# A change to a kernel

A Trainium2 kernel in Tile. Each change is traced through the code before it is run; then its result is given, and at the end why.

## The inputs

From the reference program:

~~~python
D_MODEL = 1024
BATCH = 1
SEQ = 256
DEPTH = 2
RET_HEADS = 4
RET_DK = 64
RET_DV = 128
RET_CHUNK = 128
ROPE_BASE = 10000.0
POOL_GROUPS = 4
POOL_DIM = 128
POOL_WINDOWS = (2, 4, 8, 16)
GDN_HEADS = 4
GDN_DK = 128
GDN_DV = 128
GDN_CONV = 4
GDN_CHUNK = 64
BRANCH_W = 512
N_BRANCH = 3
MOE_GROUPS = 4
MOE_EXPERTS_PER_GROUP = 4
MOE_TOP_K = 2
MOE_HIDDEN = 512
N_EXPERTS = MOE_GROUPS * MOE_EXPERTS_PER_GROUP
DEEPNORM_ALPHA = (2 * DEPTH) ** 0.25
DEEPNORM_BETA = (8 * DEPTH) ** -0.25
LN_EPS = 1e-5
RMS_EPS = 1e-6
IN_SIZES = (RET_HEADS * RET_DK, RET_HEADS * RET_DK, RET_HEADS * RET_DV, RET_HEADS * RET_DV,
            POOL_GROUPS * POOL_DIM,
            GDN_HEADS * GDN_DK, GDN_HEADS * GDN_DK, GDN_HEADS * GDN_DV, GDN_HEADS * GDN_DV,
            GDN_HEADS, GDN_HEADS,
            N_BRANCH * D_MODEL)
IN_COLS = sum(IN_SIZES)
kernel_name = "hybrid_retention_pool_gdn_hiermoe_deepnorm"
~~~

The reference program's inputs, by name, type and shape:

~~~text
x: float32 [1, 256, 1024]
w_in: float32 [2, 1024, 7176]
pool_w: float32 [2, 4, 128, 128]
pool_scale: float32 [2, 512]
conv_w: float32 [2, 4, 1536]
A_log: float32 [2, 4]
dt_bias: float32 [2, 4]
gdn_norm_w: float32 [2, 128]
w_branch: float32 [2, 3, 512, 1024]
w_out: float32 [2, 1024, 1024]
ln1_g: float32 [2, 1024]
ln1_b: float32 [2, 1024]
router_coarse_w: float32 [2, 1024, 4]
router_coarse_b: float32 [2, 4]
router_fine_w: float32 [2, 1024, 16]
router_fine_b: float32 [2, 16]
w_gate: float32 [2, 16, 1024, 512]
w_up: float32 [2, 16, 1024, 512]
w_down: float32 [2, 16, 512, 1024]
ln2_g: float32 [2, 1024]
ln2_b: float32 [2, 1024]
~~~

## The kernel

This version passes the check below. Parts that the changes do not touch are left out, as marked.

~~~python
import math
from contextlib import ExitStack
import numpy as np
import concourse.bass as bass
import concourse.tile as tile
from concourse import mybir
from concourse._compat import with_exitstack
F32 = mybir.dt.float32
F32R = mybir.dt.float32r
I32 = mybir.dt.int32
BF16 = mybir.dt.bfloat16
AF = mybir.ActivationFunctionType
ALU = mybir.AluOpType
AX = mybir.AxisListType
ET = mybir.EngineType
PSUM = bass.MemoryType.PSUM
P = 128
T = 256
D = 1024
# ... lines 20 to 24 left out
SLOTS = 32
NE = 16
BIG = 1e30
COL = {"rqk": 0, "rv": 512, "rg": 1024, "pu": 1536, "gq": 2048, "gk": 2560, "gv": 3072, "gz": 3584,
       "ba": 4096, "gate": 4104}
GROUPS = (0, 2, 1, 3)
# ... lines 31 to 45 left out
def make_consts():
# ... lines 47 to 63 left out
    for w in WINDOWS:
        cnt = np.minimum(t + 1, w)
# ... lines 66 to 84 left out
def trunk(ctx: ExitStack, tc: tile.TileContext, x, w_in, pool_w, pool_scale, conv_w, A_log, dt_bias, gdn_norm_w,
# ... lines 86 to 89 left out
    cpool = ctx.enter_context(tc.tile_pool(name="cpool", bufs=1))
# ... lines 91 to 93 left out
    pg_ = ctx.enter_context(tc.tile_pool(name="pg", bufs=1, space=PSUM))
    uid = [0]
    def mk(shape, tag, dt=F32, bufs=1, pool_=None):
        uid[0] += 1
        return (pool_ or pool).tile(shape, dt, tag=tag, name=f"{tag}_{uid[0]}", bufs=bufs)
    def ps_a():
        return mk([P, 512], "a", bufs=4, pool_=pa)
    turn = [0]
    def ps_t():
        turn[0] += 1
        if turn[0] > 0 and turn[0] % 4 == 0:
            return mk([P, 512], "g", bufs=1, pool_=pg_)
        return mk([P, 512], "t", bufs=3, pool_=pt)
    def ps4():
        return ps_t().rearrange("p (h i) -> p h i", h=4)
    def ps2():
        return ps_t().rearrange("p (h i) -> p h i", h=2)
    def page(tag, dt=F32, bufs=1, n=1024):
        return mk([P, n], tag, dt, bufs)
    def h4(t):
        return t.rearrange("p (h i) -> p h i", h=4)
# ... lines 115 to 117 left out
        if name in dbg:
            nc.gpsimd.dma_start(dbg[name], ap)
    def small(tag, shape, dt=F32, bufs=1):
        return mk(shape, "s_" + tag, dt, bufs)
    xt = cpool.tile([P, 2, D], F32, name="xt")
    cst = cpool.tile([P, DENSE_0], F32, name="cst")
    for b in range(2):
        nc.sync.dma_start(xt[:, b, :], x[0, b * P:(b + 1) * P, :])
        if b == 0:
# ... lines 127 to 132 stand in the diff
            return cst[:, o:o + w]
        if o < DENSE_1:
            return Mb[8][:, o - DENSE_0:o - DENSE_0 + w]
        return Mb[9][:, o - DENSE_1:o - DENSE_1 + w]
    ident, lt, maskd, tri, ones = C("ident"), C("lt"), C("maskd"), C("tri"), C("ones")
    sel8, selr, sel4 = C("sel8"), C("selr"), C("sel4")
    mlev = C("mlev").rearrange("p (l i) -> p l i", l=6)
    iota = C("iota")
    band0 = C("band")[:, 0:1024].rearrange("p (g t) -> p g t", g=4)
    band1 = C("band")[:, 1024:1536].rearrange("p (g t) -> p g t", g=4)
    decay = C("decay").rearrange("p (h t) -> p h t", h=4)
    cosb = C("cos").rearrange("p (b f) -> p b f", b=2)
    sinb = C("sin").rearrange("p (b f) -> p b f", b=2)
# ... lines 146 to 158 left out
    ring = list(R)
    def unit(src, cond=None):
        r = ring.pop(0)
        ring.append(r)
        view = r.rearrange("p (a b) -> p a b", a=src.shape[1])
        if cond is None:
            nc.sync.dma_start(view, src)
        else:
            nc.sync.dma_start(view, src, cond=cond)
        return view
    def rows(ap2):
        return ap2.rearrange("(p k) c -> p k c", p=P)
    def kp(ap2):
        return ap2.rearrange("(k p) c -> p k c", p=P)
    last_pow = [None]
# ... lines 174 to 177 left out
        last_pow[0] = nc.gpsimd.tensor_tensor(r, ve, C("mhalf")[:, 0:n], op=ALU.pow)
        return r
    def layer_norm(b, halves, g_bc, b_bc):
# ... lines 181 to 196 left out
        if b == 0:
            s = slice(512, 1024)
            nc.scalar.activation(xt[:, b, s], halves[1], AF.Identity, bias=nmr, scale=r)
            nc.gpsimd.tensor_mul(xt[:, b, s], xt[:, b, s], g_bc[:, s])
            nc.gpsimd.tensor_add(xt[:, b, s], xt[:, b, s], b_bc[:, s])
    def bcast(t, src, n):
        nc.gpsimd.dma_start(t[:, 0:n], src.to_broadcast([P, n]))
        return t[:, 0:n]
    def transpose_rows(src, b, evac):
        s = src.rearrange("p (c k) -> p k c", k=8)
        for q in range(2):
            p = ps4()
            for j in range(4):
                nc.tensor.transpose(p[:, j, :], s[:, 4 * q + j, :], ident)
            evac(p, slice(4 * q, 4 * q + 4), slice(b * P, (b + 1) * P))
    def split_evac(hi, lo):
        def f(p, ks, ts_):
            nc.scalar.copy(hi[:, ks, ts_], p)
# ... lines 215 to 222 stand in the diff
        return wh, wl
    def mm3(acc, hi, lo, wh, wl, first, last):
        nc.tensor.matmul(acc, hi, wh, start=first, stop=False)
        nc.tensor.matmul(acc, lo, wh, start=False, stop=False)
        nc.tensor.matmul(acc, hi, wl, start=False, stop=last)
    def mh(t):
        return t[:, None, :].to_broadcast([P, 4, P])
    def flat(v):
# ... lines 231 to 238 stand in the diff
            acc = [ps_a(), ps_a()]
            for hf in range(2):
                u = unit(rows(w_in[l])[:, 4 * hf:4 * hf + 4, c0:c0 + 512])
                for q in range(2):
                    wh, wl = split_w(flat(u[:, 2 * q:2 * q + 2, :]))
                    for kk in range(2):
                        k = 4 * hf + 2 * q + kk
                        s = slice(kk * 512, kk * 512 + 512)
                        for b in range(2):
                            mm3(acc[b], xh[:, k, tbs[b]], xl[:, k, tbs[b]], wh[:, s], wl[:, s], k == 0, k == 7)
# ... lines 249 to 255 stand in the diff
                load_prep()
            if ci == 2:
                nc.sync.dma_start(Mb[8][:, 0:DENSE_1 - DENSE_0], consts[:, DENSE_0:DENSE_1])
                nc.sync.dma_start(Mb[9][:, 0:CONST_W - DENSE_1], consts[:, DENSE_1:CONST_W])
            for hp in range(2):
                p = ps2()
                for hh in range(2):
                    h = 2 * hp + hh
                    for b in range(2):
                        nc.tensor.transpose(p[:, hh, tbs[b]], tok[:, b, h * P:(h + 1) * P], ident)
                for hh in range(2):
                    h = 2 * hp + hh
# ... lines 268 to 279 left out
        def sm(tag, shape=None):
# ... lines 281 to 320 left out
        for s, src in ((0, K), (1, Q)):
# ... lines 322 to 330 left out
        for hh in range(2):
# ... lines 332 to 341 left out
        brk, rqs = sm("brk"), sm("rqs")
# ... lines 343 to 350 left out
        pg = ps_t()[:, 0:8]
        nc.tensor.matmul(pg, lt, g.rearrange("p b h -> p (b h)"), start=True, stop=True)
        nc.vector.tensor_copy(gp.rearrange("p b h -> p (b h)"), pg)
        for b in range(2):
            gb = ps4()
# ... lines 356 to 408 left out
        for lev in range(1, 6):
            for b in range(2):
                ul = h4(page("ul", bufs=2, n=512))
# ... lines 412 to 415 left out
                zs = h4(page("zs", bufs=2, n=512))
# ... lines 417 to 440 left out
        for b in range(2):
            po = ps4()
            vn = h4(page("ul", bufs=2, n=512))
            for c in range(2):
# ... lines 445 to 466 left out
                else:
                    last = 64 * c + 63
                    for h in range(4):
                        nc.vector.scalar_tensor_tensor(Sst[:, h, :], Sst[:, h, :], E[:, b, h, last:last + 1],
                                                       p[:, h, :], op0=ALU.mult, op1=ALU.add)
            junk = page("t2", bufs=2, n=512)
            for h in range(4):
                nc.scalar.activation(GO[:, b, h, :], po[:, h, :], AF.Identity, scale=rqs[:, b, h:h + 1])
                nc.scalar.activation(junk[:, 0:P], GO[:, b, h, :], AF.Square, accum_out=oss[:, b, h:h + 1])
        nc.vector.tensor_scalar_mul(oss, oss, 1.0 / P)
        orr = rstd_of(oss.rearrange("p b h -> p (b h)"), 8, RMS_EPS, "orr")
        orr = orr.rearrange("p (b h) -> p b h", b=2)
        dump(f"gdn_o{l}", GO)
        mixed = [None, None]
        def new_y():
            return mk([P, 4, T], "yh", F32R), mk([P, 4, T], "yl", F32R)
        def lift(r, yh, yl):
# ... lines 484 to 490 stand in the diff
                    nc.scalar.activation(gates[b][:, half * 512:half * 512 + 512], acc[b], AF.Sigmoid)
            acc = [[ps_a(), ps_a()], [ps_a(), ps_a()]]
            us = [unit(kp(w_branch[l, r])[:, 2 * hf:2 * hf + 2, :]) for hf in range(2)]
            for half in range(2):
                s = slice(half * 512, half * 512 + 512)
                ws = [split_w(u[:, :, s], 512) for u in us]
                order = [(k, b) for k in range(2) for b in range(2)] + [(k, b) for b in range(2) for k in (2, 3)]
                for k, b in order:
                    wh, wl = ws[k // 2]
                    c = slice(k % 2 * 512, k % 2 * 512 + 512)
                    mm3(acc[b][half], yh[:, k, tbs[b]], yl[:, k, tbs[b]], wh[:, c], wl[:, c], k == 0, k == 3)
                for b in range(2):
                    if first:
                        nc.vector.tensor_tensor(mixed[b][:, s], acc[b][half], gates[b][:, s], op=ALU.mult)
                    else:
                        nc.vector.tensor_tensor(gates[b][:, s], acc[b][half], gates[b][:, s], op=ALU.mult)
                        (nc.gpsimd if r == 0 else nc.vector).tensor_add(mixed[b][:, s], mixed[b][:, s], gates[b][:, s])
        def transpose_y(src, b, yh, yl):
            p = ps4()
            for h in range(4):
                nc.tensor.transpose(p[:, h, :], src[:, h, :], ident)
# ... lines 512 to 518 stand in the diff
        rv = bh4(Mb[7][:, 0:1024])
        for b in range(2):
            nc.scalar.copy(rv[:, b], h4(acc[b]))
        rot = Mb[6][:, 0:1024].rearrange("p (b c) -> p b c", b=2)
        qkT = Mb[6][:, 1024:2048].rearrange("p (j t) -> p j t", j=4)
        for b in range(2):
            src = rtok[:, b, :].rearrange("p (h s f) -> p h s f", h=8, s=2)
            dst = rot[:, b, :].rearrange("p (h s f) -> p h s f", h=8, s=2)
            xc = page("t2", bufs=2, n=512).rearrange("p (h s f) -> p h s f", h=8, s=2)
            xs = page("t2", bufs=2, n=512).rearrange("p (h s f) -> p h s f", h=8, s=2)
            nc.gpsimd.tensor_mul(xc, src, cosb[:, b, None, None, :].to_broadcast([P, 8, 2, 32]))
            nc.gpsimd.tensor_mul(xs, src, sinb[:, b, None, None, :].to_broadcast([P, 8, 2, 32]))
            nc.vector.tensor_sub(dst[:, :, 0, :], xc[:, :, 0, :], xs[:, :, 1, :])
            nc.vector.tensor_add(dst[:, :, 1, :], xs[:, :, 0, :], xc[:, :, 1, :])
            p = ps4()
# ... lines 534 to 538 left out
        for hh in range(2):
# ... lines 540 to 549 left out
        for b in range(2):
# ... lines 551 to 555 left out
            nc.scalar.copy(ro[:, b], p)
# ... lines 557 to 559 left out
        rrs = rstd_of(rmv[:, :, 1], 8, LN_EPS, "rrs")
        acc = proj(COL["rg"])
        sg = bh4(Mb[6][:, 1024:2048])
        for b in range(2):
            nc.scalar.activation(sg[:, b], h4(acc[b]), AF.Silu)
        for b in range(2):
            for h in range(4):
                nc.vector.tensor_scalar(ro[:, b, h, :], ro[:, b, h, :], rmv[:, 4 * b + h, 0:1],
                                        rrs[:, 4 * b + h:4 * b + h + 1], op0=ALU.subtract, op1=ALU.mult)
# ... lines 569 to 578 stand in the diff
        for q in range(2):
            p = ps2()
            for gg in range(2):
                gi = 2 * q + gg
                gs = slice(gi * P, (gi + 1) * P)
                nc.tensor.matmul(p[:, gg, 0:P], pu[:, 0, gs], band0[:, gi, 0:P], start=True, stop=True)
                nc.tensor.matmul(p[:, gg, P:T], pu[:, 0, gs], band0[:, gi, P:T], start=True, stop=False)
                nc.tensor.matmul(p[:, gg, P:T], pu[:, 1, gs], band1[:, gi, :], start=False, stop=True)
            nc.vector.tensor_copy(pT[:, 2 * q:2 * q + 2, :], p)
            p = ps2()
            for gg in range(2):
                gi = 2 * q + gg
                nc.tensor.matmul(p[:, gg, :], pw[:, gi, :], pT[:, gi, :], start=True, stop=True)
            for gg in range(2):
                gi = 2 * q + gg
# ... lines 594 to 598 left out
        yh, yl = new_y()
        for b in range(2):
            transpose_y(ro[:, b], b, yh, yl)
        lift(0, yh, yl)
        acc = proj(COL["gz"])
        nwb = bcast(sm("row", [P, P]), gdn_norm_w[l:l + 1, :], P)
        nwz = Dm
        for b in range(2):
            nc.scalar.activation(nwz[:, b], h4(acc[b]), AF.Silu)
            nc.gpsimd.tensor_mul(nwz[:, b], nwz[:, b], mh(nwb))
            for h in range(4):
                nc.vector.scalar_tensor_tensor(GO[:, b, h, :], GO[:, b, h, :], orr[:, b, h:h + 1], nwz[:, b, h, :],
                                               op0=ALU.mult, op1=ALU.mult)
        yh, yl = new_y()
        for b in range(2):
            transpose_y(GO[:, b], b, yh, yl)
# ... lines 615 to 626 stand in the diff
            ws = [split_w(u[:, kk, :]) for kk in range(2)]
            order = [(kk, b) for kk in range(2) for b in range(2)] if u4 < 3 else [(kk, b) for b in range(2) for kk in range(2)]
            for kk, b in order:
                k = 2 * u4 + kk
                wh, wl = ws[kk]
                for half in range(2):
                    s = slice(half * 512, half * 512 + 512)
                    mm3(acc[b][half], mxh[:, k, tbs[b]], mxl[:, k, tbs[b]], wh[:, s], wl[:, s], k == 0, k == 7)
        for b in range(2):
            for half in range(2):
                s = slice(half * 512, half * 512 + 512)
                nc.vector.scalar_tensor_tensor(xt[:, b, s], xt[:, b, s], ALPHA, acc[b][half], op0=ALU.mult, op1=ALU.add)
            layer_norm(b, [xt[:, b, 0:512], xt[:, b, 512:1024]], lng, lnb)
        dump(f"x1_{l}", xt)
        wr = small("wsm", [P, 8, 32])
        nc.vector.memset(wr, 0.0)
        nc.gpsimd.dma_start(wr[:, :, 0:4], rows(rc_w[l]))
        nc.gpsimd.dma_start(wr[:, :, 4:20], rows(rf_w[l]))
        rbn, rb = small("rbn", [P, 20]), small("rb", [P, 20])
        nc.gpsimd.dma_start(rbn[:, 0:4], rc_b[l:l + 1, :].to_broadcast([P, 4]))
        nc.gpsimd.dma_start(rbn[:, 4:20], rf_b[l:l + 1, :].to_broadcast([P, 16]))
# ... lines 648 to 654 stand in the diff
            transpose_rows(xt[:, b, :], b, ev32)
        p = ps_t()
        for i in range(2):
            for j in range(4):
                k = 4 * i + j
                nc.tensor.matmul(p[32 * j:32 * j + 32, 0:T], wr[:, k, :], xT[:, k, :],
                                 start=i == 0, stop=i == 1, tile_position=(0, 32 * j))
        part = page("zs", bufs=2, n=512)
        nc.vector.tensor_copy(part[:, 0:T], p[:, 0:T])
        plg = ps_t()[:, 0:40].rearrange("p (b c) -> p b c", b=2)
        for b in range(2):
            routed = nc.tensor.matmul(plg[:, b, :], part[:, tbs[b]], selr, start=True, stop=True)
        lg = small("lg", [P, 2, 20])
        nc.vector.tensor_tensor(lg, plg, rb[:, None, :].to_broadcast([P, 2, 20]), op=ALU.add)
        acc = [[ps_a(), ps_a()], [ps_a(), ps_a()]]
        aid = small("row", [P, P])
        nc.gpsimd.tensor_scalar_mul(aid, ident, ALPHA)
        def start_acc(b, after):
            with tc.issue_after(after.ins):
# ... lines 674 to 685 stand in the diff
        other = lg5[:, :, None, :].to_broadcast([P, 10, 4, 4])
        own = lg5[:, :, :, None].to_broadcast([P, 10, 4, 4])
        ge, gt = (page("ul", bufs=2, n=160).rearrange("p (b x) -> p b x", b=2) for _ in range(2))
        beat = small("beat", [P, 2, 5, 4])
        nc.vector.tensor_tensor(ge.rearrange("p b (g e o) -> p (b g) e o", g=5, e=4), other, own, op=ALU.is_ge)
        nc.vector.tensor_tensor(gt.rearrange("p b (g e o) -> p (b g) e o", g=5, e=4), other, own, op=ALU.is_gt)
        nc.vector.tensor_tensor(ge, ge, C("before")[:, None, :].to_broadcast([P, 2, 80]), op=ALU.mult)
        nc.vector.tensor_tensor(ge, ge, gt, op=ALU.max)
        nc.vector.tensor_reduce(beat.rearrange("p b g e -> p (b g e)"),
                                ge.rearrange("p b (x o) -> p (b x) o", o=4), axis=AX.X, op=ALU.add)
        ohg = small("ohg", [P, 2, 4])
        nc.vector.tensor_scalar(ohg, beat[:, :, 0, :], 0.0, None, op0=ALU.is_equal)
        fine = beat[:, :, 1:5, :]
        og = ohg[:, :, :, None].to_broadcast([P, 2, 4, 4])
        sel = small("sel", [P, 2, 4, 4], BF16)
        for b in range(2):
            nc.vector.scalar_tensor_tensor(sel[:, b].rearrange("p e g -> p g e"), fine[:, b], 1.5, og[:, b],
                                           op0=ALU.is_lt, op1=ALU.mult)
        sel = sel.rearrange("p b e g -> p (b e g)")
        pp = ps_t()[:, 0:48]
        nc.tensor.matmul(pp[:, 0:32], trib, sel, start=True, stop=False)
# ... lines 707 to 734 stand in the diff
        e2, w1 = small("e2", [P, 2]), small("w1", [P, 2])
        for b in range(2):
            nc.vector.scalar_tensor_tensor(oh1[:, b], fine[:, b], 0.0, og[:, b], op0=ALU.is_equal, op1=ALU.mult)
            nc.vector.scalar_tensor_tensor(oh2[:, b], fine[:, b], 1.0, og[:, b], op0=ALU.is_equal, op1=ALU.mult)
        nc.vector.tensor_reduce(mx, lg[:, :, 0:4], axis=AX.X, op=ALU.max)
        nc.vector.tensor_sub(dif, oh2, oh1)
        nc.vector.tensor_sub(ce, lg[:, :, 0:4], b4(mx))
        nc.vector.tensor_mul(dif, dif, lg[:, :, 4:20].rearrange("p b (g e) -> p b g e", g=4))
        nc.scalar.activation(ce, ce, AF.Exp)
        nc.vector.tensor_reduce(e2, dif.rearrange("p b g e -> p b (g e)"), axis=AX.X, op=ALU.add)
        nc.vector.tensor_reduce(pg, ce, axis=AX.X, op=ALU.add)
        nc.scalar.activation(e2, e2, AF.Exp)
        nc.vector.reciprocal(pg, pg)
        nc.vector.tensor_scalar_add(w1, e2, 1.0)
        nc.vector.reciprocal(w1, w1)
        nc.vector.tensor_mul(w1, w1, pg)
        nc.vector.tensor_mul(e2, e2, w1)
        comb = small("comb", [P, 2, 4, 4])
        for b in range(2):
            nc.vector.tensor_scalar_mul(oh1[:, b], oh1[:, b], w1[:, b:b + 1])
        for b in range(2):
            nc.vector.scalar_tensor_tensor(comb[:, b].rearrange("p e g -> p g e"), oh2[:, b], e2[:, b:b + 1], oh1[:, b],
# ... lines 757 to 951 stand in the diff
    for b in range(2):
        nc.sync.dma_start(out[0, b * P:(b + 1) * P, :], xt[:, b, :])
_INS = ["x", "w_in", "pool_w", "pool_scale", "conv_w", "A_log", "dt_bias", "gdn_norm_w", "w_branch", "w_out",
        "ln1_g", "ln1_b", "router_coarse_w", "router_coarse_b", "router_fine_w", "router_fine_b",
        "w_gate", "w_up", "w_down", "ln2_g", "ln2_b"]
_OUTS = [((1, T, D), "float32")]
def kernel(**inputs):
    import concourse.bacc as _bacc
    from concourse.bass_utils import run_bass_kernel_spmd as _run
# ... lines 961 to 963 left out
    for name in _INS + ["consts"]:
        a = np.ascontiguousarray(inputs[name])
        arrays[f"in_{name}_dram"] = a
        args.append(nc.dram_tensor(f"in_{name}_dram", a.shape, mybir.dt.from_np(a.dtype), kind="ExternalInput").ap())
    for i, (shape, dtype) in enumerate(_OUTS):
        dt = mybir.dt.from_np(np.dtype(dtype))
        args.append(nc.dram_tensor(f"out_{i}_dram", shape, dt, kind="ExternalOutput").ap())
# ... lines 971 to 974 left out
~~~

## The check

Each version is built for the chip and then run in the instruction-level simulator with its race detector on. The run must end, and the outputs must be finite and agree with the reference within bounds. A version can fail by a data race, a semaphore race, a deadlock, NaN or inf, wrong values, a read of memory that it has not written, or a refusal by the build. The simulator fills memory that was never written with NaN and refuses most reads of bytes that still belong to an earlier tile. Tile gives a tile its slot at its first write; tiles of one tag take their slots in the order in which the code first writes them, while other ready work may be reordered; a deadlock over slots is found when the kernel is built.

## Change 1, to the kernel above

~~~diff
--- before.py
+++ after.py
@@ -127,6 +127,14 @@
             nc.sync.dma_start(cst[:, 0:FIRST_W], consts[:, 0:FIRST_W])
     R = [mk([P, 2048], f"R{i}") for i in range(5)]
     Mb = [mk([P, 2048], f"M{i}") for i in range(10)]
+    T16 = mk([P, 2048], "T16")
+    toks = [T16[:, 0:1024], T16[:, 1024:2048]]
+    whs, wls = [], []
+    def nxt(slots):
+        slots.append(slots.pop(0))
+        return slots[-1]
+    def slots(dt):
+        return [mk([P, 2048], n, dt) for n in ("X1", "X2", "W0", "W1")]
     def C(name):
         o, w = CONST[name]
         if o < DENSE_0:
@@ -215,8 +223,8 @@
             nc.vector.tensor_sub(lo[:, ks, ts_], p, hi[:, ks, ts_])
         return f
     def split_w(src, n=None):
-        wh = mk([P, 1024], "wh", F32R, 3)
-        wl = mk([P, 1024], "wl", F32R, 2)
+        wh = nxt(whs)
+        wl = nxt(wls)
         h, lo = (wh, wl) if n is None else (w.rearrange("p (k n) -> p k n", n=n) for w in (wh, wl))
         nc.scalar.copy(h, src)
         nc.vector.tensor_sub(lo, src, h)
@@ -231,8 +239,10 @@
         return v.rearrange("p a b -> p (a b)")
     tbs = [slice(0, P), slice(P, T)]
     for l in range(DEPTH):
-        xh = mk([P, 8, T], "xh", F32R)
-        xl = mk([P, 8, T], "xl", F32R)
+        X1, X2, W0, W1 = slots(F32R)
+        whs[:] = [W0[:, 0:1024], W0[:, 1024:2048], mk([P, 1024], "W2", F32R)]
+        wls[:] = [W1[:, 0:1024], W1[:, 1024:2048]]
+        xh, xl = (t.rearrange("p (k t) -> p k t", k=8) for t in (X1, X2))
         for b in range(2):
             transpose_rows(xt[:, b, :], b, split_evac(xh, xl))
         def proj(c0):
@@ -249,7 +259,7 @@
             return acc
         def gdn_conv(which, ci, cv):
             acc = proj(COL[which])
-            tok = page("tok", bufs=2).rearrange("p (b c) -> p b c", b=2)
+            tok = nxt(toks).rearrange("p (b c) -> p b c", b=2)
             for b in range(2):
                 nc.scalar.copy(tok[:, b, :], acc[b])
             if l == 0 and ci == 1:
@@ -484,7 +494,7 @@
             first = mixed[0] is None
             if first:
                 mixed[:] = [page(f"mix{b}") for b in range(2)]
-            gates = [page("tok", bufs=2) for b in range(2)]
+            gates = [nxt(toks) for b in range(2)]
             for half in range(2):
                 acc = proj(COL["gate"] + r * 1024 + half * 512)
                 for b in range(2):
@@ -512,7 +522,7 @@
             nc.scalar.copy(yh[:, :, tbs[b]], p)
             nc.vector.tensor_sub(yl[:, :, tbs[b]], p, yh[:, :, tbs[b]])
         acc = proj(COL["rqk"])
-        rtok = page("tok", bufs=2).rearrange("p (b c) -> p b c", b=2)
+        rtok = nxt(toks).rearrange("p (b c) -> p b c", b=2)
         for b in range(2):
             nc.scalar.copy(rtok[:, b, :], acc[b])
         acc = proj(COL["rv"])
@@ -569,10 +579,10 @@
             nc.gpsimd.tensor_mul(ro[:, b], ro[:, b], sg[:, b])
         dump(f"ret{l}", ro)
         acc = proj(COL["pu"])
-        pu = page("tok", bufs=2).rearrange("p (b c) -> p b c", b=2)
+        pu = nxt(toks).rearrange("p (b c) -> p b c", b=2)
         for b in range(2):
             nc.scalar.copy(pu[:, b, :], acc[b])
-        pw = h4(page("t2", bufs=2, n=512))
+        pw = h4(Mb[7][:, 0:512])
         nc.gpsimd.dma_start(pw, pool_w[l].rearrange("g c d -> c g d"))
         pT = sc0
         yh, yl = new_y()
@@ -615,12 +625,11 @@
         lift(2, yh, yl)
         for b in range(2):
             dump(f"mixed{l}_{b}", mixed[b])
-        mxh = mk([P, 8, T], "xh", F32R)
-        mxl = mk([P, 8, T], "xl", F32R)
+        mxh, mxl = xh, xl
         for b in range(2):
             transpose_rows(mixed[b], b, split_evac(mxh, mxl))
-        lng = bcast(page("tok", bufs=2), ln1_g[l:l + 1, :], D)
-        lnb = bcast(page("tok", bufs=2), ln1_b[l:l + 1, :], D)
+        lng = bcast(nxt(toks), ln1_g[l:l + 1, :], D)
+        lnb = bcast(nxt(toks), ln1_b[l:l + 1, :], D)
         acc = [[ps_a(), ps_a()], [ps_a(), ps_a()]]
         for u4 in range(4):
             u = unit(rows(w_out[l])[:, 2 * u4:2 * u4 + 2, :])
@@ -648,7 +657,8 @@
         for at, g in enumerate(GROUPS):
             nc.gpsimd.tensor_copy(rb[:, at:at + 1], rbn[:, g:g + 1])
             nc.gpsimd.tensor_copy(rb[:, 4 + 4 * at:8 + 4 * at], rbn[:, 4 + 4 * g:8 + 4 * g])
-        xT = mk([P, 8, T], "xh")
+        X1, X2, W0, W1 = slots(F32)
+        xT = X1.rearrange("p (k t) -> p k t", k=8)
         def ev32(p, ks, ts_):
             nc.scalar.copy(xT[:, ks, ts_], p)
         for b in range(2):
@@ -674,12 +684,6 @@
                 for half in range(2):
                     nc.tensor.matmul(acc[b][half], aid, xt[:, b, half * 512:half * 512 + 512], start=True, stop=False)
         start_acc(0, routed)
-        xth = [mk([P, D], "wh", F32R, 3) for b in range(2)]
-        xtl = [mk([P, D], "wl", F32R, 2) for b in range(2)]
-        for b in range(2):
-            nc.scalar.copy(xth[b], xt[:, b, :])
-            with tc.issue_after(last_pow[0].ins):
-                nc.gpsimd.tensor_sub(xtl[b], xt[:, b, :], xth[b])
         def b4(t):
             return t[:, :, None].to_broadcast([P, 2, 4])
         lg5 = lg.rearrange("p b (g e) -> p (b g) e", g=5)
@@ -707,28 +711,37 @@
         nc.tensor.matmul(pp[:, 16:32], onesb, sel[:, 0:16], start=False, stop=True)
         nc.tensor.matmul(pp[:, 32:48], onesb, sel[:, 0:16], start=True, stop=False)
         counted = nc.tensor.matmul(pp[:, 32:48], onesb, sel[:, 16:32], start=False, stop=True)
-        start_acc(1, counted)
         pos = small("pos", [P, 2, 16])
         nc.vector.scalar_tensor_tensor(pos.rearrange("p b e -> p (b e)"), pp[:, 0:32], 1.0, sel, op0=ALU.add, op1=ALU.mult)
-        G = mk([P, 2, NE, SLOTS], "wh", F32R, 3)
-        for b in range(2):
-            nc.vector.tensor_tensor(G[:, b], pos[:, b, :, None].to_broadcast([P, NE, SLOTS]),
-                                    iota[:, None, 0:SLOTS].to_broadcast([P, NE, SLOTS]), op=ALU.is_equal)
+        G2 = page("t2", bufs=2, n=512).rearrange("p (i b e s) -> p i b e s", i=2, b=2, e=4)
+        gT2 = mk([P, 2, T], "t2", F32R, 2)
+        def quad_slots(q):
+            G = G2[:, q % 2]
+            for b in range(2):
+                nc.vector.tensor_tensor(G[:, b], pos[:, b, 4 * q:4 * q + 4, None].to_broadcast([P, 4, SLOTS]),
+                                        iota[:, None, 0:SLOTS].to_broadcast([P, 4, SLOTS]), op=ALU.is_equal)
+            return [G[:, b].rearrange("p e s -> p (e s)") for b in range(2)]
+        xks = [xt[:, b, :].rearrange("p (c k) -> p k c", k=8) for b in range(2)]
+        xgs = [X1[:, 1024 * i:1024 * i + 1024].rearrange("p (k s) -> p k s", k=8) for i in range(2)]
+        def gather(dst, picks, ks, turns):
+            p = ps_t()
+            width = dst.shape[2]
+            view = p[:, 0:len(ks) * width].rearrange("p (k s) -> p k s", s=width)
+            for i, k in enumerate(ks):
+                for b in range(2):
+                    done = nc.tensor.matmul(view[:, i, :], xks[b][:, k, :], picks[b], start=b == 0, stop=b == 1)
+            if turns % 2:
+                nc.vector.tensor_copy(dst[:, ks[0]:ks[-1] + 1, :], view)
+            else:
+                nc.scalar.copy(dst[:, ks[0]:ks[-1] + 1, :], view)
+            return done
+        Gq = quad_slots(0)
         cnt = small("cnt", [P, 16], I32)
         nc.vector.tensor_copy(cnt, pp[:, 32:48])
-        turn[0] += 1
-        xg = [mk([P, 4, NE * SLOTS], "xl"), mk([P, 4, NE * SLOTS], "xh")]
-        for k in range(8):
-            p = ps_t()
-            for b in range(2):
-                for i, xx in enumerate((xth[b], xtl[b])):
-                    nc.tensor.matmul(p, xx.rearrange("p (c k) -> p k c", k=8)[:, k, :],
-                                     G[:, b].rearrange("p e s -> p (e s)"), start=b + i == 0, stop=b + i == 2)
-            if k % 2:
-                nc.scalar.copy(xg[k // 4][:, k % 4, :], p)
-            else:
-                nc.vector.tensor_copy(xg[k // 4][:, k % 4, :], p)
-        scratch = page("t2", bufs=2, n=128)
+        for i in range(4):
+            done = gather(xgs[0], Gq, [2 * i, 2 * i + 1], i)
+        start_acc(1, done)
+        scratch = page("zs", bufs=2, n=512)[:, 0:128]
         oh1, oh2, dif = (scratch[:, 32 * i:32 * i + 32].rearrange("p (b g e) -> p b g e", b=2, g=4)
                          for i in range(3))
         mx, ce, pg = small("mx", [P, 2]), small("ce", [P, 2, 4]), small("pg", [P, 2])
@@ -757,195 +770,216 @@
                                            op0=ALU.mult, op1=ALU.add)
         comb = comb.rearrange("p b e g -> p b (e g)")
         dump(f"comb{l}", comb)
-        def scatter(gT, ys, halves=(0, 1), last=False):
+        spv = nc.values_load_multi_w_load_instructions(cnt[0:1, :], engines=[ET.SP], min_val=0, max_val=T)[1]
+        dense_ring = list(ring)
+        ring[:] = [Mb[i] for i in (0, 1, 2, 3, 4, 8, 7, 9, 6, 5)] + ring + [W0, W1, X2, T16]
+        held = len(ring)
+        units = []
+        def expert_unit(i):
+            e, j = divmod(i, 6)
+            we_ = GROUPS[e % 4] * 4 + e // 4
+            if j < 4:
+                src = rows((w_up if j % 2 else w_gate)[l, we_])[:, 4 * (j // 2):4 * (j // 2) + 4, :]
+            else:
+                src = kp(w_down[l, we_])[:, 2 * (j - 4):2 * (j - 4) + 2, :]
+            units.append(unit(src, spv[e] > 0 if i >= held else None))
+        def fetch(upto):
+            while len(units) < min(upto, 6 * NE):
+                expert_unit(len(units))
+        hhs = [page("ul", bufs=2, n=512) for _ in range(2)]
+        y = page("mix0")
+        for t in hhs:
+            nc.gpsimd.memset(t, 0.0)
+        nc.gpsimd.memset(y, 0.0)
+        gu = mk([P, 512], "g", bufs=1, pool_=pg_)
+        turn[0] = -100000
+        def weigh(hi, lo, src, w):
+            nc.scalar.activation(hi, src, AF.Identity, scale=w)
+            nc.vector.scalar_tensor_tensor(lo, src, w, hi, op0=ALU.mult, op1=ALU.subtract)
+        def picks(e, base, rep, n):
+            gg = small("wsm", [P, 2, rep, n])
             for b in range(2):
-                for half in halves:
-                    for i, yy in enumerate(ys):
-                        nc.tensor.matmul(acc[b][half], gT[:, tbs[b]], yy[:, half * 512:half * 512 + 512], start=False,
-                                         stop=last and i == 1)
-        gwT = mk([P, 4, T], "tok", F32R, 2)
-        wq = small("wq", [P, 4])
-        flat_G = [G[:, b].rearrange("p e s -> p (e s)").bitcast(F32) for b in range(2)]
-        def slot_rows(after):
-            with tc.issue_after(after.ins):
-                for q in range(4):
-                    p = ps_t()
-                    for b in range(2):
-                        nc.tensor.transpose(p[:, tbs[b]], flat_G[b][:, q * P:(q + 1) * P], ident)
-                    nc.scalar.copy(gwT[:, q, :], p[:, 0:T])
-        def slot_weights(after):
-            p = ps_t()[:, 0:16].rearrange("p (q e) -> p q e", q=4)
-            with tc.issue_after(after.ins):
-                for q in range(4):
-                    for b in range(2):
-                        nc.tensor.matmul(p[:, q, :], flat_G[b][:, q * P:(q + 1) * P], comb[:, b, 4 * q:4 * q + 4],
-                                         start=b == 0, stop=b == 1)
-            w4 = scratch[:, 96:112].rearrange("p (q e) -> p q e", q=4)
-            nc.vector.tensor_tensor(w4, p, C("quad")[:, None, :].to_broadcast([P, 4, 4]), op=ALU.mult)
-            nc.vector.tensor_reduce(wq, w4, axis=AX.X, op=ALU.add)
-        def picks(e, base, tag):
-            gg = page(tag, bufs=2, n=256).rearrange("p (b s) -> p b s", b=2)
-            for b in range(2):
-                nc.vector.tensor_scalar(gg[:, b, :], iota, float(base), pos[:, b, e:e + 1], op0=ALU.add, op1=ALU.is_equal)
-            return gg
-        def widen(gg, wg, wu, ho, split):
-            if split:
-                xo = [mk([P, 8, P], "yh", F32R), mk([P, 8, P], "yl", F32R)]
-            else:
-                xo = [mk([P, 8, P], "yh")]
-            for q in range(2):
-                p = ps4()
-                for j in range(4):
-                    for b in range(2):
-                        nc.tensor.matmul(p[:, j, :], xt[:, b, :].rearrange("p (c k) -> p k c", k=8)[:, 4 * q + j, :],
-                                         gg[:, b, :], start=b == 0, stop=b == 1)
-                nc.scalar.copy(xo[0][:, 4 * q:4 * q + 4, :], p)
-                if split:
-                    nc.vector.tensor_sub(xo[1][:, 4 * q:4 * q + 4, :], p, xo[0][:, 4 * q:4 * q + 4, :])
-            pr = ps_t(), ps_t()
-            for p, w in zip(pr, (wg, wu)):
-                for hf in range(2):
-                    for q in range(2):
-                        if split:
-                            wh, wl = split_w(flat(w[hf][:, 2 * q:2 * q + 2, :]))
-                        for kk in range(2):
-                            k = 4 * hf + 2 * q + kk
-                            s = slice(kk * 512, kk * 512 + 512)
-                            if split:
-                                mm3(p, xo[0][:, k, :], xo[1][:, k, :], wh[:, s], wl[:, s], k == 0, k == 7)
-                            else:
-                                nc.tensor.matmul(p, xo[0][:, k, :], w[hf][:, 2 * q + kk, :], start=k == 0, stop=k == 7)
-            nc.scalar.activation(ho, pr[0], AF.Silu)
-            nc.vector.tensor_mul(ho, ho, pr[1])
-        def narrow(e, gg, wd, ho, split):
-            goT = mk([P, T], "s_wsm", F32R)
+                nc.vector.tensor_scalar(gg[:, b], iota[:, None, 0:n].to_broadcast([P, rep, n]), float(base),
+                                        pos[:, b, e:e + 1], op0=ALU.add, op1=ALU.is_equal)
+            return [gg[:, b, 0, :] for b in range(2)], [gg[:, b].rearrange("p r s -> p (r s)") for b in range(2)]
+        def slot_turn(e, gg, goT):
             wo = small("wo", [P, 1])
             p = ps_t()
             for b in range(2):
-                nc.tensor.transpose(p[:, tbs[b]], gg[:, b, :], ident)
+                nc.tensor.transpose(p[:, tbs[b]], gg[b], ident)
             for b in range(2):
-                nc.tensor.matmul(p[:, T:T + 1], gg[:, b, :], comb[:, b, e:e + 1], start=b == 0, stop=b == 1)
-            nc.scalar.copy(goT, p[:, 0:T])
-            nc.scalar.copy(wo, p[:, T:T + 1])
+                nc.tensor.matmul(p[:, T:T + 1], gg[b], comb[:, b, e:e + 1], start=b == 0, stop=b == 1)
+            nc.vector.tensor_copy(goT, p[:, 0:T])
+            nc.vector.tensor_copy(wo, p[:, T:T + 1])
+            return wo
+        def overflow_64(e, base):
+            u = units[6 * e:6 * e + 6]
+            gg, twice = picks(e, base, 2, 64)
+            buf = page("yh", n=768)
+            xo = buf[:, 0:512].rearrange("p (k s) -> p k s", k=8)
+            hoT = buf[:, 512:768].rearrange("p (k s) -> p k s", k=4)
+            goT = mk([P, 512], "zs", F32R, 2)[:, 0:T]
+            for i in range(2):
+                gather(xo, gg, list(range(4 * i, 4 * i + 4)), i)
+            p = ps_t()
+            for k in range(8):
+                for j in range(2):
+                    nc.tensor.matmul(p[64 * j:64 * j + 64, :], xo[:, k, :], u[j + 2 * (k // 4)][:, k % 4, :],
+                                     start=k == 0, stop=k == 7, tile_position=(0, 64 * j))
+            ho = page("yl", n=512)
+            nc.scalar.activation(ho[64:128, :], p[0:64, :], AF.Silu)
+            nc.vector.tensor_mul(ho[64:128, :], ho[64:128, :], p[64:128, :])
+            wo = slot_turn(e, twice, goT)
+            p = ps_t()
+            for k in range(4):
+                nc.tensor.transpose(p[:, 64 * k:64 * k + 64], ho[64:128, k * P:(k + 1) * P], ident[64:128, 64:128])
+            nc.scalar.copy(hoT, p[:, 0:T].rearrange("p (k s) -> p k s", k=4))
+            p = ps_t()
+            for k in range(4):
+                for j in range(2):
+                    nc.tensor.matmul(p[64 * j:64 * j + 64, :], hoT[:, k, :], u[4 + k // 2][:, k % 2, 512 * j:512 * j + 512],
+                                     start=k == 0, stop=k == 3, tile_position=(0, 64 * j))
+            yo = mk([P, 2, 512], "mix1", F32R)
+            weigh(yo[:, 0, :], yo[:, 1, :], p, wo)
+            for i in range(2):
+                for b in range(2):
+                    for j in range(2):
+                        r = slice(64 * j, 64 * j + 64)
+                        nc.tensor.matmul(acc[b][j], goT[r, tbs[b]], yo[r, i, :], start=False, stop=False)
+        def overflow_128(e, base):
+            u = units[6 * e:6 * e + 6]
+            gg, once = picks(e, base, 1, P)
+            xo = page("yh").rearrange("p (k s) -> p k s", k=8)
+            for i in range(2):
+                gather(xo, gg, list(range(4 * i, 4 * i + 4)), i)
+            pr = ps_t(), ps_t()
+            for j, p in enumerate(pr):
+                for k in range(8):
+                    nc.tensor.matmul(p, xo[:, k, :], u[j + 2 * (k // 4)][:, k % 4, :], start=k == 0, stop=k == 7)
+            ho = page("yl", n=512)
+            nc.scalar.activation(ho, pr[0], AF.Silu)
+            nc.vector.tensor_mul(ho, ho, pr[1])
+            goT = mk([P, 512], "zs", F32R, 2)[:, 0:T]
+            wo = slot_turn(e, once, goT)
             p = ps4()
             for k in range(4):
                 nc.tensor.transpose(p[:, k, :], ho[:, k * P:(k + 1) * P], ident)
-            if split:
-                hoT = [mk([P, 4, P], "zs", F32R, 2), mk([P, 4, P], "ul", F32R, 2)]
-                nc.scalar.copy(hoT[0], p)
-                nc.vector.tensor_sub(hoT[1], p, hoT[0])
-            else:
-                hoT = [h4(page("zs", bufs=2, n=512))]
-                nc.scalar.copy(hoT[0], p)
-            yo = mk([P, D], "yh", F32R), mk([P, D], "yl", F32R)
-            py = ps_t(), ps_t()
-            for k in range(4):
-                wk = wd[k // 2][:, k % 2, :]
-                if split:
-                    wh, wl = split_w(wk)
-                for half in range(2):
-                    s = slice(half * 512, half * 512 + 512)
-                    if split:
-                        mm3(py[half], hoT[0][:, k, :], hoT[1][:, k, :], wh[:, s], wl[:, s], k == 0, k == 3)
-                    else:
-                        nc.tensor.matmul(py[half], hoT[0][:, k, :], wk[:, s], start=k == 0, stop=k == 3)
+            hoT = h4(page("zs", bufs=2, n=512))
+            nc.scalar.copy(hoT, p)
+            hi, lo = mk([P, D], "mix1", F32R), mk([P, D], "yl", F32R)
             for half in range(2):
                 s = slice(half * 512, half * 512 + 512)
-                weigh(yo, py[half], wo, s)
-                scatter(goT, yo, (half,))
-        def weigh(ys, src, w, s):
-            nc.scalar.activation(ys[0][:, s], src, AF.Identity, scale=w)
-            nc.vector.scalar_tensor_tensor(ys[1][:, s], src, w, ys[0][:, s], op0=ALU.mult, op1=ALU.subtract)
-        ring[:] = [Mb[i] for i in (0, 1, 2, 3, 4, 8, 7, 9, 6, 5)] + ring
-        spv = nc.values_load_multi_w_load_instructions(cnt[0:1, :], engines=[ET.SP], min_val=0, max_val=T)[1]
-        def fetch(e):
-            we_ = GROUPS[e % 4] * 4 + e // 4
-            srcs = []
-            for i in range(2):
-                srcs += [rows(w_gate[l, we_])[:, 4 * i:4 * i + 4, :], rows(w_up[l, we_])[:, 4 * i:4 * i + 4, :]]
-            for i in range(2):
-                srcs.append(kp(w_down[l, we_])[:, 2 * i:2 * i + 2, :])
-            us = [unit(src, spv[e] > 0 if 6 * e + i >= len(ring) else None) for i, src in enumerate(srcs)]
-            return us[0:4:2], us[1:4:2], us[4:6]
-        def gate_up(e, half, w, p):
-            es = slice(e * SLOTS, (e + 1) * SLOTS)
-            for k in range(4 * half, 4 * half + 4):
+                p = ps_t()
+                for k in range(4):
+                    nc.tensor.matmul(p, hoT[:, k, :], u[4 + k // 2][:, k % 2, s], start=k == 0, stop=k == 3)
+                weigh(hi[:, s], lo[:, s], p, wo)
+                for yy in (hi, lo):
+                    for b in range(2):
+                        nc.tensor.matmul(acc[b][half], goT[:, tbs[b]], yy[:, s], start=False, stop=False)
+        def gate_up(e):
+            xg = xgs[e // 4 % 2]
+            es = slice(e % 4 * SLOTS, (e % 4 + 1) * SLOTS)
+            p, hh = gu, hhs[e % 2]
+            for k in range(8):
                 for j in range(4):
                     c = (j % 2) * 256
-                    done = nc.tensor.matmul(p[32 * j:32 * j + 32, 0:256], xg[k // 4][:, k % 4, es],
-                                     w[j // 2][half][:, k % 4, c:c + 256], start=k == 0, stop=k == 7,
+                    nc.tensor.matmul(p[32 * j:32 * j + 32, 0:256], xg[:, k, es],
+                                     units[6 * e + j // 2 + 2 * (k // 4)][:, k % 4, c:c + 256], start=k == 0, stop=k == 7,
                                      tile_position=(0, 32 * j))
-            return done
-        def scatter_quad(q, last=False):
-            ys = mk([P, D], "mix1", F32R), mk([P, D], "yl", F32R)
-            for half in range(2):
-                s = slice(half * 512, half * 512 + 512)
-                weigh(ys, y[:, s], wq[:, q:q + 1], s)
-                scatter(gwT[:, q, :], ys, (half,), last)
-        w = fetch(0)
-        gu = mk([P, 512], "g", bufs=1, pool_=pg_).rearrange("p (i c) -> p i c", i=2)
-        turn[0] = -1000
-        p = gu[:, 0]
-        gate_up(0, 0, w, p)
-        for e in range(NE):
-            done = gate_up(e, 1, w, p)
-            if e % 4 == 0:
-                if e:
-                    scatter_quad(e // 4 - 1)
-                y = page("mix0")
-            hh = page("ul", bufs=2, n=512)
             nc.scalar.activation(hh[64:128, 0:256], p[0:64, 0:256], AF.Silu)
             nc.vector.tensor_mul(hh[64:128, 256:512], hh[64:128, 0:256], p[64:128, 0:256])
-            if e == 0:
-                slot_rows(done)
-                slot_weights(done)
-            with tc.issue_after(done.ins):
-                n = nc.values_load(cnt[0:1, e:e + 1], engines=[ET.PE, ET.DVE, ET.Activation], min_val=0, max_val=T,
-                                   skip_runtime_bounds_check_because="a count of tokens, at most T")
-            gg = picks(e, SLOTS, "t2")
-            ho, ho_more = page("mix1", n=512), page("ul", bufs=2, n=512)
-            with tc.If(n > SLOTS):
-                with tc.If(n > SLOTS + P):
-                    widen(picks(e, SLOTS + P, "zs"), w[0], w[1], ho_more, False)
-                widen(gg, w[0], w[1], ho, True)
-            if e + 1 < NE:
-                w_next = fetch(e + 1)
-                p_next = gu[:, (e + 1) % 2]
-                gate_up(e + 1, 0, w_next, p_next)
+        def turned(e):
+            hh = hhs[e % 2]
             p = ps_t()[:, 0:128].rearrange("p (c s) -> p c s", c=2)
             for c in range(2):
                 nc.tensor.transpose(p[:, c, :], hh[64:128, 256 + c * P:256 + (c + 1) * P], ident[64:128, 64:128])
             hT = small("hT", [P, 2, 2, SLOTS])
             nc.vector.tensor_copy(hT, p.rearrange("p c (f s) -> p f c s", f=2))
+            return hT
+        def down(e, hT):
             p = ps_t()
             for k in range(4):
                 for j in range(4):
                     nc.tensor.matmul(p[32 * j:32 * j + 32, 0:256], hT[:, k // 2, k % 2, :],
-                                     w[2][k // 2][:, k % 2, 256 * j:256 * j + 256], start=k == 0, stop=k == 3,
+                                     units[6 * e + 4 + k // 2][:, k % 2, 256 * j:256 * j + 256], start=k == 0, stop=k == 3,
                                      tile_position=(0, 32 * j))
             ys = slice(32 * (e % 4), 32 * (e % 4) + 32)
-            if e % 4 < 3:
-                y4 = page("zs", bufs=2, n=256)
-                nc.scalar.copy(y4, p[:, 0:256])
             for j in range(4):
-                dst, rs = y[ys, 256 * j:256 * j + 256], slice(32 * j, 32 * j + 32)
-                if e % 4 < 3:
-                    nc.gpsimd.tensor_copy(dst, y4[rs, :])
-                elif j % 2:
-                    nc.vector.tensor_copy(dst, p[rs, 0:256])
+                dst, src = y[ys, 256 * j:256 * j + 256], p[32 * j:32 * j + 32, 0:256]
+                if j % 2:
+                    nc.vector.tensor_copy(dst, src)
                 else:
-                    nc.scalar.copy(dst, p[rs, 0:256])
-            with tc.If(n > SLOTS):
-                with tc.If(n > SLOTS + P):
-                    narrow(e, picks(e, SLOTS + P, "zs"), w[2], ho_more, False)
-                narrow(e, gg, w[2], ho, True)
-            if e + 1 < NE:
-                w, p = w_next, p_next
-        scatter_quad(NE // 4 - 1, True)
+                    nc.scalar.copy(dst, src)
+        def slot_rows(G, q):
+            p = ps_t()
+            for b in range(2):
+                nc.tensor.transpose(p[:, tbs[b]], G[b], ident)
+            for b in range(2):
+                nc.tensor.matmul(p[:, T:T + 4], G[b], comb[:, b, 4 * q:4 * q + 4], start=b == 0, stop=b == 1)
+            gT = gT2[:, q % 2]
+            nc.scalar.copy(gT, p[:, 0:T])
+            wq, w4 = small(("mx", "pg")[q % 2], [P, 1]), small("ce", [P, 4])
+            nc.vector.tensor_tensor(w4, p[:, T:T + 4], C("quad"), op=ALU.mult)
+            nc.vector.tensor_reduce(wq, w4, axis=AX.X, op=ALU.add)
+            return gT, wq
+        def scatter(gT, wq, last=False):
+            hi, lo = mk([P, D], "mix1", F32R), mk([P, D], "yl", F32R)
+            for half in range(2):
+                s = slice(half * 512, half * 512 + 512)
+                weigh(hi[:, s], lo[:, s], y[:, s], wq)
+                for i, yy in enumerate((hi, lo)):
+                    for b in range(2):
+                        nc.tensor.matmul(acc[b][half], gT[:, tbs[b]], yy[:, s], start=False, stop=last and i == 1)
+        fetch(held)
+        ahead = small("brk", [P, 1])
+        nc.scalar.activation(ahead, comb[:, 0, 0:1], AF.Silu)
+        ns = {}
+        rowsq = {}
+        Gs = {0: Gq}
+        for e in range(NE):
+            q = e // 4
+            ns[e] = nc.values_load(cnt[0:1, e:e + 1], engines=[ET.PE, ET.DVE, ET.Activation], min_val=0, max_val=T,
+                                   skip_runtime_bounds_check_because="a count of tokens, at most T")
+            with tc.If(ns[e] > 0):
+                with tc.If(ns[e] > SLOTS) as more:
+                    with tc.If(ns[e] > SLOTS + 64) as most:
+                        overflow_128(e, SLOTS)
+                        gate_up(e)
+                    with most.Else():
+                        overflow_64(e, SLOTS)
+                        gate_up(e)
+                    with tc.If(ns[e] > SLOTS + P):
+                        overflow_64(e, SLOTS + P)
+                        with tc.If(ns[e] > SLOTS + P + 64):
+                            overflow_64(e, SLOTS + P + 64)
+                with more.Else():
+                    gate_up(e)
+            if e:
+                hT = turned(e - 1)
+            if e % 4 == 1 and q < 3:
+                Gs[q + 1] = quad_slots(q + 1)
+            if q < 3:
+                ks = ([], [0, 1], [2, 3, 4], [5, 6, 7])[e % 4]
+                if ks:
+                    gather(xgs[(q + 1) % 2], Gs[q + 1], ks, e)
+            if e % 4 == 2:
+                rowsq[q] = slot_rows(Gs[q], q)
+            if e % 4 == 1 and q:
+                scatter(*rowsq[q - 1])
+            if e:
+                with tc.If(ns[e - 1] > 0):
+                    down(e - 1, hT)
+            fetch(6 * e + 4 + held)
+        hT = turned(NE - 1)
+        with tc.If(ns[NE - 1] > 0):
+            down(NE - 1, hT)
+        scatter(*rowsq[3], True)
         turn[0] = 0
+        gb = ring[0]
         ring[:] = [r for r in ring if any(r is x_ for x_ in R)]
-        lng = bcast(page("tok", bufs=2), ln2_g[l:l + 1, :], D)
-        lnb = bcast(page("yh"), ln2_b[l:l + 1, :], D)
+        lng, lnb = gb[:, 0:1024], gb[:, 1024:2048]
+        nc.sync.dma_start(lng, ln2_g[l:l + 1, :].to_broadcast([P, D]))
+        nc.sync.dma_start(lnb, ln2_b[l:l + 1, :].to_broadcast([P, D]))
         for b in range(2):
             layer_norm(b, acc[b], lng, lnb)
         dump(f"x2_{l}", xt)
~~~

### Trace

1. Hunks in order.
- H1: new F32 tile `T16` [128, 2048]; `toks` are its halves; `nxt` rotates a list; `slots(dt)` makes tags X1, X2, W0, W1 (bufs 1).
- H2: `split_w` takes `wh`, `wl` from `whs`, `wls`.
- H3: per layer `slots(F32R)`; `whs` = W0 halves plus tag W2; `wls` = W1 halves; `xh`, `xl` = X1, X2.
- H4 to H7: `tok`, `gates`, `rtok`, `pu` come from `toks`; `pw` moves to `Mb[7][:, 0:512]`.
- H8: `mxh`, `mxl` reuse `xh`, `xl`; ln1 rows in `toks`.
- H9: `slots(F32)`; `xT` = X1.
- H10: `xth`, `xtl` removed.
- H11: `G2`, `gT2` on tag t2; `xgs` = X1 halves; `gather` through `ps_t`; `scratch` on zs.
- H12: ring of 19; `hhs` on ul; `y` on mix0; `overflow_64`, `overflow_128`; `gate_up` inside If blocks; `gu` on PSUM tag g; ln2 rows in `ring[0]`.

2. SBUF. Removed per partition: xh 8, xl 8, wh 12, wl 8, tok 8 = 44 KiB. Added: X1, X2, W0, W1, T16 at 8 each, W2 4 = 44 KiB. yh, yl, mix1 stay at 4 KiB; t2 and zs at 2 KiB a slot. wsm goes to 2·2·64·4 = 1024 bytes, equal to `wr` (8·32·4). No growth.

3. Rotation in H2 to H8. Does a rotated view get overwritten before it is read? `lift` takes two `split_w` results before its matmuls: `wls` has two entries, `whs` three, so the pairs are distinct. `gates` takes both `toks` halves; `pu` is last read in the band matmuls, before any later `lift`. `lng`, `lnb` are the two halves. `pw` overwrites `rv`, and the printed code after it never names `rv`. `mxh` overwrites `xh` after `lift(2, ...)`, the last projection. Tile tracks these as accesses to one tile, in program order.

4. Tag t2. `G2` is first written by `quad_slots(0)`, `gT2` at e = 2 in `slot_rows`: two live tiles, two slots. Overwrites: `quad_slots(2)` at e = 5 rewrites half 0, last read by `slot_rows(Gs[0], 0)` at e = 2. `gT2[:, 0]` is rewritten at e = 10, after `scatter(*rowsq[0])` at e = 5. `wq`: tag mx at e = 2, read e = 5; pg at e = 6, read e = 9; mx e = 10, read e = 13; pg e = 14, read at the end. No slot cycle.

5. PSUM tag g. `gu` is created before `turn[0] = -100000`; from then `ps_t` gives only t. The earlier `gather` calls may take g and are evacuated before `gu` is written. `pp` is last read by the copy into `cnt`, printed before the gathers, so its bank frees without them.

6. `xgs`. X1 holds `xT` until the router matmuls, then `gather` fills half 0 with k = 0..7. Half 1 is filled at e = 1, 2, 3 with [0,1], [2,3,4], [5,6,7]; the widest view is 3·128 = 384 columns. Half 0 is rewritten from e = 5, after `gate_up(3)`. In `gather` each k opens and closes its group before the next `start`, which clears bits and not data. Every k is written before use.

7. Ring. `held` = 10 + 5 + 4 = 19. `fetch(19)` loads units 0..18 unconditionally. After expert e, `fetch(6e + 23)` adds units up to 6e+22, replacing those up to 6e+3. At e = 0: units 19..22 replace 0..3, already read by `gate_up(0)`. At e = 1: units 23..28 replace 4..9; 4 and 5 are read by `down(0)`, printed just before; 6..9 by `gate_up(1)`. Expert e+1 needs up to 6e+11, loaded. At e = 13 the total reaches 96; `ring[0]` is then slot 96 mod 19 = 1, holding unit 77 (expert 12), finished before the ln2 loads. A skipped load has `spv[e] == 0`, and its readers sit under `ns[e] > 0` from the same `cnt`.

8. Slot coverage. Base 32 with 64 slots covers 32..95; with 128 covers 32..159; then 160..223 and 224..287. Complete for counts up to 256, given the iota convention of the old `picks`, which is kept. `twice` repeats 64 slots so that `goT` rows 0..63 and 64..127 match the two column halves of `p` and `wo`. Shapes agree.

9. `y` order. `down(4)` at e = 5 writes rows 0..31; `scatter(*rowsq[0])` is printed before it and after `down(3)` at e = 4. For a skipped expert, `hhs` and `y` are memset, so stale values are finite and meet zero columns of `G`. `turned` reads columns 256..511 of rows 64..127, covered by the memset.

10. `down` now reads one PSUM tile from ScalarE and VectorE, in different quadrants; the old code did this for e % 4 == 3, and Tile serializes same-bank pairs of two engines. Closed by that tracker.

11. The closing matmuls of `overflow_64`. The lines are `r = slice(64 * j, 64 * j + 64)` and `matmul(acc[b][j], goT[r, tbs[b]], yo[r, i, :])`. K is 64, so j = 0 is row tile 0 and j = 1 is row tile 64. j = 0 writes `acc[b][0]`, j = 1 `acc[b][1]`: different row tiles go to different banks. The Trainium skill, PSUM — Partial Sum Buffer, forbids two row tiles in one bank at once; among these eight matmuls that does not occur. `ps_t` neighbours: `turned` transposes use rows 64..127 only, into their own tile. The remaining question is a 64-row write against full-array writes to the same `acc` bank (`start_acc`, `scatter`). Those lie outside the If block, which is scheduled as a unit, and the collision is stated for tiles of one tiling mode. Inside a block a following `overflow_64` uses the same row tile per bank. After `overflow_128`, bank `acc[b][1]` gets a full write and then a row-64 write, with gather, Silu and `weigh` dependencies between them.

12. Operands. The same matmuls take F32R operands with the row tile at partition 64; for float32r on a half-height tile the Trainium skill does not say. `yo`, `hi`, `lo`, `goT`, `gT` are written as F32R by compute engines; `G2` and `xgs` are F32 on both sides of their matmuls. `ho[64:128]` times `p[64:128]` has one PSUM input and equal start partitions.

13. Slots inside If. In `overflow_128`, zs holds `goT` and `hoT`, two slots; `scratch` was released after `comb`. yl holds `ho`, released by the transposes, then `lo`. t holds at most `pr` plus one. `gu` gets its first write inside conditional branches, in three of them, and lives across all blocks; how the builder assigns that slot is not printed. Each read of `gu` follows a write in the same `gate_up`, with `start=k == 0` per quadrant.

14. Weighing. No printed line leads to a certain fault. Open risks, in order of being met: a build refusal or slot deadlock over `gu` first written in a branch or the F32R half-height matmul; then a reported bank conflict on `acc`. The riskiest traced access is the ring overwrite of units 4 and 5, closed by `down(e - 1, hT)` standing before `fetch(6 * e + 4 + held)`. The forecast is a pass, with moderate confidence.

Verdict before the run: it passes the check (chance of passing: 57 in 100).

### Result

The version passed the check.

## Why change 1 passed

A near version deadlocked:

~~~text
DeadlockException: Deadlock detected!
Tile t2_289_2573 (needed by I-2525, BassTileConditionalBlock from kernel.py::942) is waiting for a slot of tag 't2' of pool 'pool' (bufs=2); only 1 of that tag's slots is held (by t2_264_2288), but this control-flow block can't start until as many are free as its body uses.
Tile s_row_1441_12337 (needed by I-12338, InstTensorScalarPtr from kernel.py::681) is waiting for a slot of tag 's_row' of pool 'pool' (bufs=1); all of that tag's slots are held by s_row_1392_11866.
If the tiles on a line above must be live at the same time, raise bufs= for their tag or give some of them another tag.
  line 1004, in kernel: with tile.TileContext(nc) as tc:
~~~

From that version to this one:

~~~diff
--- before.py
+++ after.py
@@ -583,5 +583,5 @@
         for b in range(2):
             nc.scalar.copy(pu[:, b, :], acc[b])
-        pw = h4(page("t2", bufs=2, n=512))
+        pw = h4(Mb[7][:, 0:512])
         nc.gpsimd.dma_start(pw, pool_w[l].rearrange("g c d -> c g d"))
         pT = sc0
@@ -715,4 +715,5 @@
         nc.vector.scalar_tensor_tensor(pos.rearrange("p b e -> p (b e)"), pp[:, 0:32], 1.0, sel, op0=ALU.add, op1=ALU.mult)
         G2 = page("t2", bufs=2, n=512).rearrange("p (i b e s) -> p i b e s", i=2, b=2, e=4)
+        gT2 = mk([P, 2, T], "t2", F32R, 2)
         def quad_slots(q):
             G = G2[:, q % 2]
@@ -818,5 +819,5 @@
             xo = buf[:, 0:512].rearrange("p (k s) -> p k s", k=8)
             hoT = buf[:, 512:768].rearrange("p (k s) -> p k s", k=4)
-            goT = mk([P, 512], "t2", F32R, 2)[:, 0:T]
+            goT = mk([P, 512], "zs", F32R, 2)[:, 0:T]
             for i in range(2):
                 gather(xo, gg, list(range(4 * i, 4 * i + 4)), i)
@@ -859,5 +860,5 @@
             nc.scalar.activation(ho, pr[0], AF.Silu)
             nc.vector.tensor_mul(ho, ho, pr[1])
-            goT = mk([P, 512], "t2", F32R, 2)[:, 0:T]
+            goT = mk([P, 512], "zs", F32R, 2)[:, 0:T]
             wo = slot_turn(e, once, goT)
             p = ps4()
@@ -916,5 +917,5 @@
             for b in range(2):
                 nc.tensor.matmul(p[:, T:T + 4], G[b], comb[:, b, 4 * q:4 * q + 4], start=b == 0, stop=b == 1)
-            gT = mk([P, 512], "zs", F32R, 2)[:, 0:T]
+            gT = gT2[:, q % 2]
             nc.scalar.copy(gT, p[:, 0:T])
             wq, w4 = small(("mx", "pg")[q % 2], [P, 1]), small("ce", [P, 4])
~~~

The tightest place is slot counting for tags used inside the nested `tc.If` blocks. The rule comes from the message: a control-flow block "can't start until as many are free as its body uses".

In the near version both overflow paths took `goT = mk([P, 512], "t2", F32R, 2)`. Tag t2 has two slots, and one was held by t2_264_2288, likely `G2`, which is rewritten up to e = 9 and read by `slot_rows` at e = 14. The outer block calls the overflow functions four times, so its body likely counted as needing both slots, with one free. `G2` is released only after later blocks run, so the wait never ends. The s_row line is likely a consequence: the second layer's `aid` waits behind the stalled first layer.

This version has `goT = mk([P, 512], "zs", F32R, 2)[:, 0:T]` in both paths, so no block body allocates t2. That needs both zs slots free at each block: `part` and `scratch` are finished before the loop, and `slot_rows` now writes `gT = gT2[:, q % 2]` instead of a zs tile that would live until `scatter`. `G2` and `gT2` fill t2's two slots outside any block. Moving `goT` alone was not run. The simulator pass settles nothing about the chip.

The trace in hindsight. Steps 4 and 13 decided it: `G2` and `gT2` fit t2, and zs is free for `goT` and `hoT`. Neither stated the rule that a block needs its slots free at entry.

Step 13's "in three of them" matches the three call sites of `gate_up(e)`, each inside a conditional branch.

Step 2's yh, yl and t2 sizes, step 3's `pw` check and step 8's iota convention rested partly on left-out lines; step 11's clearance of full against half-height writes was a guess. The result settles, for the build and for the branches that the simulator ran on these inputs, the `gu` slot, the F32R half-height matmul and the `acc` bank doubt.

To carry over. When a change allocates tiles inside `tc.If` bodies, list for each such tag the tiles from outside that stay live across the block, and check that the free slots cover what the whole body uses, counted up to the tag's `bufs`. A long-lived tile and in-block tiles on one two-slot tag deadlocked the build here.
